# A change to a kernel

A Trainium2 kernel in raw Bass. Each change is traced through the code before it is run; then its result is given, and at the end why.

## The inputs

From the reference program:

~~~python
D_MODEL = 1024
BATCH = 1
SEQ = 512
DEPTH = 1
GRID_W = 64
CTX_LEN = 256
N_HEADS = 8
N_KV_HEADS = 2
HEAD_DIM = 64
WINDOW = 128
BLOCK = 128
ROPE_BASE = 10000.0
M_HEADS = 4
M_DIM = 128
CHUNK = 128
CONV_W = 3
ATT_WIDTH = N_HEADS * HEAD_DIM
KV_WIDTH = N_KV_HEADS * HEAD_DIM
M_WIDTH = M_HEADS * M_DIM
MIX_WIDTH = ATT_WIDTH + M_WIDTH
IN_SPLITS = (ATT_WIDTH, KV_WIDTH, KV_WIDTH, M_WIDTH, M_WIDTH, M_WIDTH, M_WIDTH, 4 * M_HEADS)
IN_COLS = sum(IN_SPLITS)
N_EXPERTS = 16
EXPERT_FF = 512
CAPACITY = 2
EPS = 1e-6
NEG = -1e30
f32 = jnp.float32
DEPTH_2 = 2
A_HEADS = 8
IDX_HEADS = 4
IDX_DIM = 64
TOPK_MAX = 256
B_HEADS = 4
B_VDIM = 2 * HEAD_DIM
D_A = A_HEADS * HEAD_DIM
D_B = B_HEADS * B_VDIM
FFN_HIDDEN = -(-8 * D_MODEL // (3 * 256)) * 256
ROPE_THETA = 10000.0
DENSE_Q_BLOCK = 128
SPARSE_Q_BLOCK = 32
POS_OFFSET_MAX = 4096
D_IN = sum(IN_WIDTHS)
_drawn_inputs = setup_inputs
def setup_inputs(seed=0):
    out = dict(first_inputs(seed))
    for name, value in second_inputs(seed + 1).items():
        if name != "x":
            out[name + "_2"] = value
    return out
def setup_inputs(seed=0):
    import zlib
    import numpy as np
    out = dict(_drawn_inputs(seed))
    spreads = {}
    factors = {'norm1_w': 6.505,
     'norm2_w': 5.445,
     'q_norm_w': 8.0,
     'k_norm_w': 8.0,
     'sink': 8.0,
     'mlstm_norm_w': 5.97,
     'a_q_norm_2': 8.0,
     'a_k_norm_2': 8.0,
     'idx_k_norm_2': 5.566,
     'b_q_norm_2': 5.604,
     'b_k_norm_2': 6.222,
     'b_subln_2': 12.657,
     'ffn_norm_2': 2.829}
    for name, (base, spread) in spreads.items():
        noise = np.random.default_rng([zlib.crc32(name.encode()), seed]).standard_normal(out[name].shape)
        drawn = base * np.exp(spread * noise) if base else spread * noise
        out[name] = __import__('jax').numpy.asarray(drawn.astype(out[name].dtype))
    for name, factor in factors.items():
        out[name] = (out[name] * factor).astype(out[name].dtype)
    return out
~~~

## The kernel

This version passes the check below. Parts that the changes do not touch are left out, as marked.

~~~python
import numpy as np
import concourse.bass as bass
from concourse import mybir
from contextlib import ExitStack
F32 = mybir.dt.float32
F32R = mybir.dt.float32r
I32 = mybir.dt.int32
ALU = mybir.AluOpType
# ... lines 9 to 14 stand in the diff
def constants():
    parts = []
    def put(name, a):
        full = np.zeros((128, a.shape[1]), np.float32)
        full[:a.shape[0]] = a
        CST[name] = (sum(p.shape[1] for p in parts), a.shape[1])
        parts.append(full)
    i = np.arange(128)
    eye = np.eye(128, dtype=np.float32)
    put("ident", eye)
    put("ones", np.ones((128, 128), np.float32))
    put("strict", (i[:, None] < i[None]).astype(np.float32))
    put("iota", np.tile(np.arange(64, dtype=np.float32), (128, 1)))
    z = np.zeros((128, 128), np.float32)
    m0 = np.where(i[None] >= i[:, None], 0, NEG)
# ... lines 30 to 38 stand in the diff
    tok = np.arange(512)
    ang = np.concatenate([(tok // 64).astype(f)[:, None] * freqs, (tok % 64).astype(f)[:, None] * freqs], 1)
    cos, sin = np.cos(ang.astype(np.float64)).astype(f), np.sin(ang.astype(np.float64)).astype(f)
    c2 = np.concatenate([cos, cos], 1).reshape(4, 128, 64).transpose(1, 0, 2).reshape(128, 256)
    s2 = np.concatenate([-sin, sin], 1).reshape(4, 128, 64).transpose(1, 0, 2).reshape(128, 256)
    put("cos1", c2)
    put("sin1", s2)
    p = np.power(10000.0, (np.arange(0, 64, 2, dtype=f) / f(64)).astype(np.float64)).astype(f)
    put("invf", np.tile(f(1) / p, (128, 1)))
    put("eps", np.full((128, 1), EPS, f))
    return np.concatenate(parts, 1).astype(f)
CONSTS = constants()
class Engine:
    def __init__(self, eng, sem):
        self.e, self.sem, self.n, self.seen = eng, sem, 0, {}
    def on(self, *after):
        for t in after:
            if t is None:
                continue
            if isinstance(t, list):
                self.on(*t)
                continue
            sem, v = t
            if self.seen.get(sem.name, 0) < v:
                self.e.wait_ge(sem, v)
                self.seen[sem.name] = v
        return self.e
    def inc(self, ins):
        self.n += 1
        ins.then_inc(self.sem, 1)
        return (self.sem, self.n)
    def last(self):
        return (self.sem, self.n)
# ... lines 72 to 77 left out
def body(nc, d, out, ctx, dump):
    def sb(name, shape, dt=F32):
        return ctx.enter_context(nc.sbuf_tensor(name, shape, dt))
    def sem(name):
        return ctx.enter_context(nc.semaphore(name))
    V = Engine(nc.vector, sem("s_v"))
    S = Engine(nc.scalar, sem("s_s"))
    G = Engine(nc.gpsimd, sem("s_g"))
    T = Engine(nc.tensor, sem("s_t"))
    Y = Engine(nc.sync, sem("s_y"))
    def dma(q, s, val, o, i, *after):
        q.on(*after).dma_start(o, i).then_inc(s, 16)
        return (s, val)
    PS = ctx.enter_context(nc.psum_tensor("PS", [128, 4096], F32))
# ... lines 92 to 96 left out
    free = Free([None] * 8)
    bk = [0]
    nb = [8]
    def bank():
        b = bk[0] % nb[0]
        while busy[b]:
            b = (b + 1) % nb[0]
        bk[0] = b + 1
        busy[b] = True
        return b
    def bank2():
        b = (bk[0] + bk[0] % 2) % nb[0]
        while busy[b] or busy[b + 1]:
            b = (b + 2) % nb[0]
        bk[0] = b + 2
        busy[b] = busy[b + 1] = True
        return b
    pend = []
    def flush(keep=0):
        while len(pend) > keep:
            pend.pop(0)()
# ... lines 118 to 126 stand in the diff
    OPL = sb("OPL", [128, 8, 512], F32R)
    RST = sb("RST", [128, 512])
    RB = sb("RB", [128, 1544])
    VT = sb("VT", [128, 256])
    MOD = sb("MOD", [128, 96])
    SM = sb("SM", [128, 512])
# ... lines 133 to 136 left out
    DN = sb("DN", [128, 2, 16])
# ... lines 138 to 140 left out
    def phase(keep, *tensors):
# ... lines 142 to 146 left out
        for (n, w, dt) in tensors:
            st = ctx.enter_context(ExitStack())
# ... lines 149 to 153 left out
    def at(o, n):
        return cur[0][:, o:o + n]
# ... lines 156 to 158 left out
    WHI, WLO = phase(0, ("WHI", NHL * 1024, F32R), ("WLO", NHL * 1024, F32R))
    RX = [None]
    wsem = [sem(f"w{i}") for i in range(NRAW + NRX)]
# ... lines 162 to 168 left out
    def plan(w, per, ncols, split, wide=False):
# ... lines 170 to 183 left out
    def start_load():
# ... lines 185 to 193 left out
        q.slot = i
        place = RAW[:, i, 0:q.kc * q.n] if i < NRAW else RX[0][:, 1024 * (i - NRAW):1024 * (i - NRAW) + q.kc * q.n]
        q.flat = place
        q.raw = place.rearrange("p (k n) -> p k n", k=q.kc)
        wcount[i] += 16
        q.d = dma(Y, wsem[i], wcount[i], q.raw, q.src.rearrange("(k p) n -> p k n", p=128), raw_free[i])
        return True
    def start_split(ahead):
# ... lines 202 to 207 left out
        w_ = 1024 if q.pad else q.kc * q.n
        if q.own:
            hi, lo = q.own
            after = None
        else:
            q.hs = nhl[0] % NHL
            nhl[0] += 1
            hi, lo = WHI[:, 1024 * q.hs:1024 * q.hs + w_], WLO[:, 1024 * q.hs:1024 * q.hs + w_]
            after = hl_free[q.hs]
        src = q.flat
        q.hi = hi.rearrange("p (k n) -> p k n", k=q.kc)
        q.lo = lo.rearrange("p (k n) -> p k n", k=q.kc)
        if q.pad:
            zero = C("lmask", 0, 128).unsqueeze(1).to_broadcast([128, 8, 128])
# ... lines 222 to 228 stand in the diff
            a = S.inc(S.on(q.d, after).activation(h_, s_, ACT.Copy))
            E = G if lo_on_pool[0] else V
            b = E.inc(E.on(a, q.d, after).tensor_tensor(l_, s_, h_.bitcast(F32), ALU.subtract))
        give(q.slot, [a, b])
        q.x = [a, b]
        return True
    def ahead(i):
        go = True
        while go:
            go = start_load()
            go = start_split(i + NHL) or go
    def take(n, kc=None):
        i = ntake[0]
        ntake[0] += 1
        ahead(i)
# ... lines 244 to 248 left out
    def used(q, tok):
        if not q.split:
            give(q.slot, tok)
        elif not q.own:
            hl_free[q.hs] = tok
    class PerK(list):
        pass
    def need(ready, k):
        return ready[k] if isinstance(ready, PerK) else ready
    def mm3(e, o, a, b, first, last):
        e.matmul(o, a[0], b[0], start=first, stop=False)
        e.matmul(o, a[0], b[1], start=False, stop=False)
        return e.matmul(o, a[1], b[0], start=False, stop=last)
    tails = []
# ... lines 263 to 268 stand in the diff
            bgq.pop(0)()
    bg_per = [0]
    def row_job(lhs, tiles, w, ncols, ready, cons):
        K = w.shape[0] // 128
        per = 2 if ncols > 256 else 4
        bs = {t: bank() for t in tiles}
        for k0 in range(0, K, per):
            p = take(ncols, per)
            for t in tiles:
                e = T.on(p.t, free[bs[t]] if k0 == 0 else None)
                for k in range(per):
                    T.on(need(ready, k0 + k))
                    mm = mm3(e, ps(bs[t], ncols), lhs(k0 + k, t), (p.hi[:, k, :], p.lo[:, k, :]),
# ... lines 282 to 329 left out
    router_piece.pad = (16, 128)
# ... lines 331 to 350 left out
        for (c0, c1) in ((0, 12), (12, 22)):
# ... lines 352 to 356 left out
    def copy(o, i, *after):
        flip[0] += 1
        if flip[0] % 2:
            return V.inc(V.on(*after).tensor_copy(o, i))
        return S.inc(S.on(*after).activation(o, i, ACT.Copy))
    def split_store(hi, lo, src, *after):
        a = S.inc(S.on(*after).activation(hi, src, ACT.Copy))
        b = V.inc(V.on(a, *after).tensor_tensor(lo, src, hi.bitcast(F32), ALU.subtract))
        return [a, b]
    def barrier():
        toks = [E.last() for E in (V, S, G, T)]
        for E in (V, S, G):
            E.on([t for t in toks if t[1]])
        return toks
    outs_n = [0]
    s_out = sem("s_out")
    def show(name, ap, tok):
        if dump is not None and name in dump:
            Y.on(tok, *[E.last() for E in (V, S, G, T) if E.n]).dma_start(dump[name], ap).then_inc(s_out, 16)
            outs_n[0] += 16
# ... lines 377 to 390 stand in the diff
    n_vr = [0]
    def vrow(name, ap, a, r):
        n = ap.shape[0]
        S.on().dma_start(vr[r:r + n, a, :], ap).then_inc(s_vr, 16)
        n_vr[0] += 16
        rows[name] = 128 * a + r
# ... lines 397 to 403 left out
    r0 = r
    r = vrow("an", d["attn_norm_2"].rearrange("a (k p) -> (a k) p", p=128), 1, 0)
    r = vrow("fn", d["ffn_norm_2"].rearrange("a (k p) -> (a k) p", p=128), 1, r)
# ... lines 407 to 412 stand in the diff
    def rb(name, ap, n):
        o = sum(rbc[k][1] for k in rbc)
        S.on().dma_start(RB[:, o:o + n], ap.partition_broadcast(128)).then_inc(s_rb, 16)
        n_rb[0] += 16
        rbc[name] = (o, n)
    def R(name, a=0, b=None):
        o, w = rbc[name]
        return RB[:, o + a:o + (w if b is None else b)]
# ... lines 421 to 431 left out
    for l in range(2):
        S.on().dma_start(at(11520 + 256 * l, 256), d["diff_lambda_2"][l].rearrange("a b -> (a b)").partition_broadcast(128))\
            .then_inc(s_rb, 16)
# ... lines 435 to 445 stand in the diff
    t = T.inc(T.e.transpose(ps(b)[:, 128:128 + r1], vr[0:r1, 1, :], ident[0:r1, 0:r1]))
    V.on(t)
    V.inc(V.e.tensor_copy(VT[:, 0:r0], ps(b)[:, 0:r0]))
    t_vt = V.inc(V.e.tensor_copy(VT[:, 128:128 + r1], ps(b)[:, 128:128 + r1]))
    free[b] = t_vt
    def vc(name, k, n=1):
        o = rows[name]
        return VT[:, o + k:o + k + n]
    LAM = SM[:, 8:16]
    lt = SM[:, 16:272]
    NSINK = SM[:, 272:280]
    t_sink = V.inc(V.on(t_rb).tensor_scalar(NSINK, R("sink"), -1.0, None, ALU.mult))
    for l in range(2):
        a4 = at(11520 + 256 * l, 256).rearrange("p (a c n) -> p a c n", a=2, c=2)
        l4 = lt[:, 0:128].rearrange("p (a n) -> p a n", a=2)
        t = V.inc(V.on(V.last()).tensor_tensor(l4, a4[:, :, 0, :], a4[:, :, 1, :], ALU.mult))
# ... lines 462 to 479 left out
    def turns(src, off, *after):
        t = V.inc(V.on(*after).tensor_scalar(kk, src, float(1 / (2 * np.pi)), off / 4.0, ALU.mult, ALU.add))
        t = V.inc(V.on(t).tensor_scalar(kk, kk, MAGIC, None, ALU.add))
        t = V.inc(V.on(t).tensor_scalar(kk, kk, MAGIC, None, ALU.subtract))
        t = V.inc(V.on(t).scalar_tensor_tensor(red, kk, -P1, src, ALU.mult, ALU.add))
        t = V.inc(V.on(t).scalar_tensor_tensor(red, kk, -P2a, red, ALU.mult, ALU.add))
        t = V.inc(V.on(t).scalar_tensor_tensor(red, kk, -P2b, red, ALU.mult, ALU.add))
        if off:
            t = V.inc(V.on(t).tensor_scalar(red, red, float(np.pi / 2), None, ALU.add))
# ... lines 489 to 494 left out
    t = S.inc(S.on(t).activation(RC2[:, :, 0:32], red, ACT.Sin))
    t_rope2 = V.inc(V.on(t).tensor_copy(RC2[:, :, 32:64], RC2[:, :, 0:32]))
# ... lines 497 to 520 stand in the diff
    tmpf = [None, None]
    class Stat:
        def __init__(self, src, N):
            self.src, self.N, self.b = src, N, bank()
        def add(self, k, ready):
            flush(1)
            N = self.N
            q = SQ[:, k % 2, 0:N]
            t = S.inc(S.on(ready, sqf[k % 2]).activation(q, self.src[:, k, :], ACT.Square))
            def do():
                e = T.on(t, free[self.b], t_c)
                self.tok = T.inc(e.matmul(ps(self.b, N), C("ones"), q, start=(k == 0), stop=(k == 7)))
                sqf[k % 2] = self.tok
            pend.append(do)
        def done(self, R_=None):
            flush()
            R_ = RST if R_ is None else R_
            t = S.inc(S.on(self.tok).activation(R_[:, 0:self.N], ps(self.b, self.N), ACT.Sqrt, bias=C("eps"),
                                                scale=1.0 / 1024))
            free[self.b] = t
            return V.inc(V.on(t).reciprocal(R_[:, 0:self.N], R_[:, 0:self.N]))
    def rstd(src, N, ready, R_=None):
        st = Stat(src, N)
        for k in range(8):
            flush(1)
            st.add(k, ready)
        return st.done(R_)
    def normed(dst, src, N, A, B, ready, tr, dfree, R_=None):
        R_ = RST if R_ is None else R_
        toks = PerK([None] * 8)
        hi, lo = dst
        tt = {}
        for s_ in range(9):
            if s_ < 8:
# ... lines 555 to 559 left out
                else:
                    a = S.inc(S.on(tt[k], dfree).activation(hi[:, k, :], TMP[:, k % 2, 0:N], ACT.Identity, bias=B(k)))
                tt[k] = [tt[k], a]
            if s_ >= 1:
                k = s_ - 1
                tmp, a = TMP[:, k % 2, 0:N], tt[k][1]
                if B is None:
                    E = G if k % 2 else V
                    b_ = E.inc(E.on(tt[k], dfree).tensor_tensor(lo[:, k, :], tmp, hi[:, k, :].bitcast(F32), ALU.subtract))
                else:
                    b_ = V.inc(V.on(tt[k], dfree).scalar_tensor_tensor(lo[:, k, :], tmp, B(k), hi[:, k, :].bitcast(F32),
                                                                       ALU.add, ALU.subtract))
                tmpf[k % 2] = [a, b_]
                toks[k] = [a, b_]
        return toks
# ... lines 575 to 582 stand in the diff
    RM = at(12032, 6144)[0:2, :]
    mb = bank()
    rmt = []
    def mod_cols(g):
        T.on(rmt[g], free[mb] if g == 0 else None)
        for j in range(4):
            m = 4 * g + j
            mm = T.e.transpose(ps(mb)[:, 2 * m:2 * m + 2], RM[:, 128 * m:128 * m + 128], ident[0:2, 0:2])
        return T.inc(mm)
    for g in range(12):
        b = bank()
        for k0 in range(0, 8, 2):
            p = take(512, 2)
            for k in range(2):
                mm = T.on(p.t, t_cs, free[b]).matmul(ps(b, 512, 2), CS[:, k0 + k, :], p.raw[:, k, :],
# ... lines 598 to 600 left out
        t = copy(RM[:, 512 * g:512 * g + 512], ps(b, 512, 2), tok)
        free[b] = t
# ... lines 603 to 608 stand in the diff
        vc("bmod", 0, 48).unsqueeze(2).to_broadcast([128, 48, 2]), ALU.add))
    free[mb] = t
    mod = MOD[:, :].rearrange("p (s k a) -> p s k a", s=6, k=8)
    AC = SM[:, 300:324].rearrange("p (a k) -> p a k", a=3)
    for i, (s, a, nm) in enumerate([(1, 0, "n1"), (1, 1, "n1"), (4, 0, "n2")]):
        t_mod = V.inc(V.on(t).scalar_tensor_tensor(AC[:, i, :], mod[:, s, :, a], 1.0, vc(nm, 0, 8), ALU.add, ALU.mult))
    show("mod", MOD[:, :], None)
    t_h = normed((OPH, OPL), XT, 512, lambda k: AC[:, 0, k:k + 1], lambda k: mod[:, 0, k, 0:1], [t_xt, t_mod], tr_x, None)
    HC = [RR1[:, 2048 * i:2048 * i + 2048].rearrange("p (k n) -> p k n", k=8) for i in range(2)]
    t_hc = normed(HC, CT, 256, lambda k: AC[:, 1, k:k + 1], lambda k: mod[:, 0, k, 1:2], [t_ct, t_mod], tr_c, None, RSC)
# ... lines 619 to 630 left out
        after = list(after) + [tabf[i]]
# ... lines 632 to 637 left out
    def norm_rope(src, nh, n0, groups, q, dst, tok, done, last_of=None):
# ... lines 639 to 646 left out
        t2 = S.inc(S.on(tq, prev).activation(s[:, 64 * n0:], q[:, 64 * n0:], ACT.Square))
# ... lines 648 to 662 left out
        def tail():
            t = V.inc(V.on(tc).reciprocal(c[:, 20 + n0:20 + nh], c[:, 10:10 + k]))
            if tb:
                t2_ = V.inc(V.on(ta, tb).tensor_tensor(s, s, m2, ALU.add))
            else:
                t2_ = ta
# ... lines 669 to 679 left out
    KT = at(12408, 1024).rearrange("p (g n) -> p g n", g=2)
    CKT = at(13432, 512).rearrange("p (g n) -> p g n", g=2)
# ... lines 682 to 688 left out
    KM = at(2048, 2048).rearrange("p (h n) -> p h n", h=4)
    CKM = at(9240, 1024).rearrange("p (h n) -> p h n", h=4)
    QO = at(17784, 2048).rearrange("p (i n) -> p i n", i=4)
    qof = [None] * 4
# ... lines 693 to 700 left out
    def turn(src, dst, n, tok, dfree=None, split=None):
# ... lines 702 to 711 left out
        free[b] = t
# ... lines 713 to 717 left out
    def cons_q(t, p, tok):
# ... lines 719 to 721 left out
        def done(c):
            def do():
                qof[i], te = turn(o, QT[:, :, 128 * t:128 * t + 128], 4, c)
                t_q.append(te)
            pend.append(do)
# ... lines 727 to 729 left out
    def cons_kv(t, p, tok):
# ... lines 731 to 733 left out
        dst = KT[:, :, 128 * t:128 * t + 128] if t < 4 else CKT[:, :, 128 * (t - 4):128 * (t - 4) + 128]
# ... lines 735 to 737 left out
        def done(c):
            c2 = V.inc(V.on(c).tensor_copy(o[:, :, 1, :], o[:, :, 0, :]))
            def do():
                qof[i], te = turn(QO[:, i, 0:256], dst, 2, c2)
                (t_k if t < 4 else t_ck).append(te)
            pend.append(do)
# ... lines 744 to 761 left out
    for n0 in range(1280, 1792, 256):
        jobs = [(j, (n0 - 1280) // 128 + j, bank(), x) for j in range(2) for x in range(2)]
        for k0 in (0, 4):
            p = take(256, 4)
            for (j, m, b, x) in jobs:
                N, src = ((512, (OPH, OPL)), (256, HC))[x]
# ... lines 768 to 772 left out
                if k0 == 4:
                    dst, toks = ((KM, t_km), (CKM, t_ckm))[x]
# ... lines 775 to 782 left out
    def cons_mv(t, p, tok):
        dst = V1[:, t] if t < 4 else CV1[:, t - 4]
        c = copy(dst[:, :, 0:128], p.rearrange("p (h e) -> p h e", h=4), tok)
# ... lines 786 to 789 left out
    def cons_mo(t, p, tok):
        c = S.inc(S.on(tok).activation(MO[:, t, :], p, ACT.Sigmoid))
        t_mo.append(c)
# ... lines 793 to 799 stand in the diff
        for k in range(8):
            mm = mm3(e, PS[:, 512 * b + o:512 * b + o + N], (p.hi[:, k, :], p.lo[:, k, :]), pair(src, k, 0, N),
                     k == 0, k == 7)
# ... lines 803 to 809 stand in the diff
    PB = AR2[:, 0:2560].rearrange("p (i n) -> p i n", i=4)
    PTB = at(15992, 1280).rearrange("p (i n) -> p i n", i=2)
# ... lines 812 to 814 left out
    class U:
        pass
    un = [0]
    def att_scores(u):
        u.b = bank() if u.n <= 512 else bank2()
        T.on(free[u.b], free[u.b + 1] if u.n > 512 else None, u.ready)
        for (c0, w, lt_, rh) in u.parts:
            mm = T.e.matmul(PS[:, 512 * u.b + c0:512 * u.b + c0 + w], lt_, rh, start=True, stop=True)
# ... lines 823 to 829 left out
        free[u.b] = t
# ... lines 831 to 843 left out
        free[b] = t
# ... lines 845 to 855 left out
    def pipeline(units, stages):
        n = len(units)
        for s in range(n + len(stages) - 1):
            for k, st in enumerate(stages):
                if 0 <= s - k < n:
                    st(units[s - k])
    units = []
    for nblk in range(4):
        for h in range(8):
# ... lines 865 to 867 left out
            lo, hi = max(0, nblk - 1), min(3, nblk + 1)
            nl = hi - lo + 1
            u.parts = [(0, 256, q_, CKT[hp:hp + 64, kv, :])]
            for j in range(0, nl, 2):
                w = min(2, nl - j) * 128
                a = 128 * (lo + j)
                u.parts.append((256 + 128 * j, w, q_, KT[hp:hp + 64, kv, a:a + w]))
            u.n = 256 + 128 * nl
            u.mask = C("cmask") if nblk == 0 else C("lmask", 0, u.n)
# ... lines 877 to 880 left out
            u.vs = [CVA[:, j, 64 * kv:64 * kv + 64] for j in range(2)] + \
                   [VA[:, lo + j, 64 * kv:64 * kv + 64] for j in range(nl)]
            u.vready = t_va
            u.h, u.blk, u.slot = h, nblk, len(units)
            units.append(u)
    a8f = [None, None]
# ... lines 887 to 892 stand in the diff
            S.on(a8f[u.blk % 2])
        att_soft(u)
        a8 = AC8[:, u.blk % 2, :]
        u.tsk = S.inc(S.on(u.tp).activation(a8[:, 16 + u.h:17 + u.h], NSINK[:, u.h:u.h + 1], ACT.Exp,
                                            bias=u.nm, scale=-1.0))
    def st3(u):
        att_turn(u, PB[:, u.j, 0:u.n], u.tp)
        pbf[u.j] = u.tt
    def st4(u):
# ... lines 902 to 905 left out
        if u.h == 7:
# ... lines 907 to 909 left out
            t = V.inc(V.on(t, u.to, yrf[i]).tensor_tensor(
                YR[:, i, :].rearrange("p (h e) -> p h e", h=8), ps(6 + i).rearrange("p (h e) -> p h e", h=8),
                a8[:, 32:40].unsqueeze(2).to_broadcast([128, 8, 64]), ALU.mult))
            free[6 + i] = t
            a8f[i] = t
            def do():
                yrf[i], te = turn(YR[:, i, :], None, 4, t,
                                   split=(OPH[:, 0:4, 128 * u.blk:128 * u.blk + 128],
                                          OPL[:, 0:4, 128 * u.blk:128 * u.blk + 128]))
                t_att.append(te)
# ... lines 920 to 937 stand in the diff
    for (src, dst, nchunk, rd, toks) in ((KM, KRW, 4, t_km, t_kr), (CKM, CKR, 2, t_ckm, t_ckr)):
        for c in range(nchunk):
            b = bank()
            T.on(free[b], rd)
            for h in range(4):
                mm = T.e.transpose(ps(b)[:, 128 * h:128 * h + 128], src[:, h, 128 * c:128 * c + 128], ident)
# ... lines 944 to 1014 stand in the diff
    t_rows = tok
    for E in (V, S, G):
# ... lines 1017 to 1029 stand in the diff
    t_wt = {}
    for h in range(4):
        b = bank()
        T.on(free[b], t_qm, t_km)
        for c in range(4):
            mm = T.e.matmul(ps(b)[:, 128 * c:128 * c + 128], KM[:, h, 128 * c:128 * c + 128],
                            QM[:, h, 128 * c:128 * c + 128], start=True, stop=True)
        t_st = T.inc(mm)
# ... lines 1038 to 1045 stand in the diff
                    (C("cmask", 384, 512) if dr else C("lmask", 256, 384)), ALU.add, ALU.min))
            free[b2] = t
            t = S.inc(S.on(t).activation(WT[:, dr, h], WT[:, dr, h], ACT.Exp))
            t = V.inc(V.on(t, t_st).scalar_tensor_tensor(
                WT[:, dr, h].rearrange("p c n -> p (c n)"), ps(b), MS, WT[:, dr, h].rearrange("p c n -> p (c n)"),
                ALU.mult, ALU.mult))
            t_wt[dr, h] = t
            rd.append(t)
        free[b] = rd
# ... lines 1055 to 1058 left out
    def scaled_k(src, w, rd):
# ... lines 1060 to 1064 left out
    for dr in range(2):
# ... lines 1066 to 1081 left out
        for dr in range(2):
# ... lines 1083 to 1123 left out
    for c in range(4):
# ... lines 1125 to 1134 left out
        _, te = turn(n.rearrange("p h e -> p (h e)"), None, 4, t,
                     split=(OPH[:, 4:8, 128 * c:128 * c + 128], OPL[:, 4:8, 128 * c:128 * c + 128]))
        t_mix.append(te)
    t_xt = []
# ... lines 1139 to 1151 left out
    st = Stat(XT, 512)
# ... lines 1153 to 1181 left out
        mm = mm3(e, ps(b), (p.hi[:, k, :], p.lo[:, k, :]), pair((OPH, OPL), k), k == 0, k == 7)
    tok = T.inc(mm)
    used(p, tok)
    t = S.inc(S.on(tok).activation(LT, ps(b, 512, 16), ACT.Copy))
    free[b] = t
# ... lines 1187 to 1190 left out
        for a, src in enumerate((OPH, OPL)):
# ... lines 1192 to 1202 left out
        mm = T.e.transpose(ps(b)[:, 16 * q:16 * q + 16], LT[:, 128 * q:128 * q + 128], ident[0:16, 0:16])
    tok = T.inc(mm)
# ... lines 1205 to 1207 left out
    free[b] = t
# ... lines 1209 to 1215 left out
        mm = T.e.transpose(PS[0:16, 512 * b + 128 * t:512 * b + 128 * t + 128], AFF[:, t, :], ident)
    t = V.inc(V.on(T.inc(mm)).tensor_copy(A16[0], PS[0:16, 512 * b:512 * b + 512]))
    free[b] = t
# ... lines 1219 to 1227 left out
        mm = T.e.transpose(ps(b)[:, 16 * q:16 * q + 16], A16[1][:, 128 * q:128 * q + 128], ident[0:16, 0:16])
    t_mk = V.inc(V.on(T.inc(mm)).tensor_copy(MK, ps(b, 64).rearrange("p (t e) -> p t e", t=4)))
    free[b] = t_mk
# ... lines 1231 to 1238 left out
    free[b] = t
# ... lines 1240 to 1263 left out
        tok = T.inc(mm)
# ... lines 1265 to 1267 left out
        free[b] = t_gc[-1]
# ... lines 1269 to 1284 left out
    def ye(g, n):
        lo = OPH if g < 4 else OPL
        return MY[:, 1024 * g + 512 * n:1024 * g + 512 * n + 512], lo[:, 2 * (g % 4) + n, :]
    AG = at(8704, 1024).rearrange("p (i n) -> p i n", i=2)
# ... lines 1289 to 1292 left out
    def gate_up(e):
# ... lines 1294 to 1311 left out
        t2 = V.inc(V.on(t).tensor_tensor(AG[:, j, :], AG[:, j, :], ps(bu_), ALU.mult))
        free[bg_], free[bu_] = t, t2
# ... lines 1314 to 1323 left out
    def down(e):
# ... lines 1325 to 1339 left out
        if i == 1:
            aef[g % 2] = tok
            for n in range(2):
                o = 512 * (yb[g] + n)
                hi, lo = ye(g, n)
# ... lines 1345 to 1360 left out
    t_xt = []
    SQ = at(0, 1024).rearrange("p (i n) -> p i n", i=2)
    sqf[0] = sqf[1] = T.last()
    st = Stat(XT, 512)
# ... lines 1365 to 1373 left out
        free[b] = t
# ... lines 1375 to 1379 left out
    for l in range(2):
        if l == 0:
            WHI, WLO = phase(0, ("WHI2", NHL * 1024, F32R), ("WLO2", NHL * 1024, F32R))
# ... lines 1383 to 1403 left out
        IQ = at(12288, 1024).rearrange("p (g n) -> p g n", g=2)
# ... lines 1405 to 1409 left out
        RL = at(16176, 1024).rearrange("p (i n) -> p i n", i=2)
        lhsx = lambda k, t: pair((OPH, OPL), k, 128 * t, 128 * t + 128)
        lo_on_pool[0] = True
        def cons_qk(wn_, dst, toks):
            tab = table(R(wn_), RC2[:, :, :], RS2[:, :, :], t_rb, t_rope2)
            def cons(t, p, tok):
# ... lines 1416 to 1418 left out
                def done(c):
                    def do():
                        qof[i], te = turn(o, dst[:, :, 128 * t:128 * t + 128], 4, c)
                        toks.append(te)
                    pend.append(do)
# ... lines 1424 to 1434 left out
        def cons_idx(t, p, tok):
# ... lines 1436 to 1440 left out
            def done(c):
                c2 = V.inc(V.on(c).tensor_copy(o[:, 320:384], o[:, 256:320]))
                def do():
                    _, te = turn(o, IQ[:, :, 128 * t:128 * t + 128], 2, c2)
                    qof[i], te2 = turn(o[:, 256:384], IK[:, :, 128 * t:128 * t + 128], 1, c2)
                    t_iq.append(te)
                    t_ik.append(te2)
                pend.append(do)
# ... lines 1449 to 1455 left out
        def index(i):
# ... lines 1457 to 1463 left out
            def head(h):
# ... lines 1465 to 1469 left out
                r_ = RL[:, h % 2, 0:n]
# ... lines 1471 to 1509 left out
        PB = at(18224, 3072).rearrange("p (i n) -> p i n", i=6)
# ... lines 1511 to 1517 left out
        units = []
# ... lines 1519 to 1543 left out
        def b2(u):
# ... lines 1545 to 1549 left out
        def b2b(u):
# ... lines 1551 to 1555 left out
            p0, p1 = PB[:, v0.j, 0:u.n], PB[:, v1.j, 0:u.n]
# ... lines 1557 to 1584 left out
        t_z = []
# ... lines 1586 to 1611 left out
        units = []
# ... lines 1613 to 1661 left out
        pipeline(all_units, [lambda u, i=i: u.st[i](u) for i in range(6)])
# ... lines 1663 to 1674 left out
        for n0 in range(0, 1024, 256):
# ... lines 1676 to 1690 left out
            for j in range(2):
# ... lines 1692 to 1694 left out
                ta = S.inc(S.on(tk[j][0], mgf[i0]).activation(MG[:, i0, :], ps(g0), ACT.Sigmoid,
                                                              bias=vc("gb", 16 * l + m)))
                tb = S.inc(S.on(tk[j][1], mgf[i1]).activation(MG[:, i1, :], ps(g1), ACT.Sigmoid,
                                                              bias=vc("gb", 16 * l + 8 + m)))
                free[g0], free[g1] = ta, tb
                ta = V.inc(V.on(ta, tk[j][2]).tensor_tensor(MG[:, i0, :], MG[:, i0, :], ps(u0), ALU.mult))
                tb = V.inc(V.on(tb, tk[j][3]).tensor_tensor(MG[:, i1, :], MG[:, i1, :], ps(u1), ALU.mult))
# ... lines 1702 to 1707 left out
        t_xt = []
        SQ = at(3072, 1024).rearrange("p (i n) -> p i n", i=2)
        sqf[0] = sqf[1] = None
        st = Stat(XT, 512)
# ... lines 1712 to 1721 left out
        t_xt = []
        for (c0, c1) in ((0, 12), (12, 22)):
# ... lines 1724 to 1749 left out
            st = Stat(XT, 512) if c0 and l == 0 else None
# ... lines 1751 to 1776 left out
def kernel(**inputs):
# ... lines 1778 to 1786 left out
    d["cst"] = nc.dram_tensor("in_cst_dram", CONSTS.shape, F32, kind="ExternalInput").ap()
# ... lines 1788 to 1791 left out
~~~

## The check

Each version is built for the chip and then run in the instruction-level simulator with its race detector on. The run must end, and the outputs must be finite and agree with the reference within bounds. A version can fail by a data race, a semaphore race, a deadlock, NaN or inf, wrong values, a read of memory that it has not written, or a refusal by the build. The simulator fills memory that was never written with NaN and refuses most reads of bytes that still belong to an earlier tile.

## Change 1, to the kernel above

~~~diff
--- before.py
+++ after.py
@@ -9,6 +9,7 @@
 ACT = mybir.ActivationFunctionType
 X = mybir.AxisListType.X
 NEG = -1e30
+WARM = (12, 12, 12)
 BG_P, BG_B, BG_A = 3, 2, 1
 EPS = 1e-6
 CST = {}
@@ -30,9 +31,9 @@
     m2 = np.where(i[None] <= i[:, None], 0, NEG)
     put("lmask", np.concatenate([z, z, m0, z, m2], 1))
     put("cmask", np.concatenate([z, z, z, m2], 1))
-    sel = np.zeros((4, 512), np.float32)
+    sel = np.zeros((36, 512), np.float32)
     for h in range(4):
-        sel[h, 128 * h:128 * h + 128] = 1
+        sel[h, 128 * h:128 * h + 128] = sel[32 + h, 128 * h:128 * h + 128] = 1
     put("sel", sel)
     f = np.float32
     freqs = np.power(10000.0, -(np.arange(16, dtype=f) / f(16)).astype(np.float64)).astype(f)
@@ -118,9 +119,9 @@
     def ps(b, n=512, m=128):
         return PS[0:m, 512 * b:512 * b + n]
     cst = sb("cst", [128, CONSTS.shape[1]])
-    def C(name, a=0, b=None, p=128):
+    def C(name, a=0, b=None, p=128, p0=0):
         o, w = CST[name]
-        return cst[0:p, o + a:o + (w if b is None else b)]
+        return cst[p0:p, o + a:o + (w if b is None else b)]
     ident = C("ident")
     XT = sb("XT", [128, 8, 512])
     OPH = sb("OPH", [128, 8, 512], F32R)
@@ -222,7 +223,9 @@
             z = G.inc(G.on(after, t_c).tensor_copy(q.hi, zero))
             z2 = G.inc(G.on().tensor_copy(q.lo, zero))
             after = [after, z, z2]
-            hi, lo, src = ([x.rearrange("p k (g n) -> p k g n", n=m)[:, :, 0:16 // g, 0:g] for (x, m, g) in (
+            hi, lo, src = ([x.rearrange("p k (b a n) -> p k b a n", a=2, b=2) if x is q.raw else
+                            x.rearrange("p k (a b n) -> p k b a n", a=2, b=2)[:, :, :, :, 0:4]
+                            for x in (q.hi, q.lo, q.raw)]) if q.pad[0] == 4 else ([x.rearrange("p k (g n) -> p k g n", n=m)[:, :, 0:16 // g, 0:g] for (x, m, g) in (
                 (q.hi, q.pad[1], q.pad[0]), (q.lo, q.pad[1], q.pad[0]), (q.raw, q.pad[0], q.pad[0]))])
         for kk_ in (range(q.kc) if q.pad else (None,)):
             h_, l_, s_ = (hi, lo, src) if kk_ is None else (hi[:, kk_], lo[:, kk_], src[:, kk_])
@@ -263,6 +266,15 @@
     def finish_tails(keep):
         while len(tails) > keep:
             tails.pop(0)()
+    def keep_warm(n):
+        if n:
+            b = bank()
+            T.on(free[b])
+            for _ in range(n):
+                T.e.matmul(ps(b), OPH[:, 0, 0:128], OPH[:, 0, :], start=True, stop=True)
+            warm_tok[0] = T.inc(T.e.matmul(ps(b), OPH[:, 0, 0:128], OPH[:, 0, :], start=True, stop=True))
+            free[b] = warm_tok[0]
+    warm_tok = [None]
     bgq = []
     def background(n):
         for _ in range(min(n, len(bgq))):
@@ -377,14 +389,10 @@
             for E in (V, S, G, T, Y):
                 E.on((s_out, outs_n[0]))
     s_c = sem("s_c")
-    t_c = dma(S, s_c, 16, cst[:, :], d["cst"])
     s_x = sem("s_x")
     AR1, RR1 = phase(2, ("AR1", 20072, F32), ("RR1", 4096, F32R))
     xr = at(0, 4096).rearrange("p (t f) -> p t f", t=4)
     cr = at(4096, 2048).rearrange("p (t f) -> p t f", t=2)
-    t_x = dma(S, s_x, 16, xr, d["x"][0].rearrange("(t p) f -> p t f", p=128))
-    s_cx = sem("s_cx")
-    t_cx = dma(S, s_cx, 16, cr, d["ctx"][0].rearrange("(t p) f -> p t f", p=128))
     s_vr = sem("s_vr")
     vr = at(8192, 256).rearrange("p (a f) -> p a f", a=2)
     rows = {}
@@ -407,6 +415,7 @@
     r = vrow("gb", d["gate_bias_2"].rearrange("a (k p) -> (a k) p", p=128), 1, r)
     r1 = r
     t_vr = (s_vr, n_vr[0])
+    t_c = dma(S, s_c, 16, cst[:, :], d["cst"])
     s_rb = sem("s_rb")
     rbc = {}
     n_rb = [0]
@@ -435,11 +444,19 @@
         n_rb[0] += 16
     t_rb = (s_rb, n_rb[0])
     s_bg = sem("s_bg")
-    bg = SM[0:4, 0:4]
+    bg = SM[0:36, 0:2]
+    t_b0 = V.inc(V.on().memset(bg, 0.0))
     with nc.allow_non_contiguous_dma(reason="a few small vectors"):
-        S.on().dma_start(bg, d["b_gates"][0].rearrange("(g h) -> h g", h=4)).then_inc(s_bg, 16)
+        for g in range(4):
+            r_ = 32 * (g // 2)
+            S.on(t_b0).dma_start(SM[r_:r_ + 4, g % 2:g % 2 + 1],
+                                 d["b_gates"][0, 4 * g:4 * g + 4].rearrange("(h a) -> h a", a=1)).then_inc(s_bg, 16)
         S.on().dma_start(pos[:, :], d["positions_2"][0].rearrange("(t p) -> p t", p=128)).then_inc(s_bg, 16)
-    t_bg = (s_bg, 32)
+    t_bg = (s_bg, 80)
+    ahead(0)
+    t_x = dma(S, s_x, 16, xr, d["x"][0].rearrange("(t p) f -> p t f", p=128), t_c)
+    s_cx = sem("s_cx")
+    t_cx = dma(S, s_cx, 16, cr, d["ctx"][0].rearrange("(t p) f -> p t f", p=128))
     b = bank()
     T.on(t_c, t_vr, free[b])
     T.e.transpose(ps(b)[:, 0:r0], vr[0:r0, 0, :], ident[0:r0, 0:r0])
@@ -497,24 +514,15 @@
     show("rc2", RC2[:, :, :], None)
     show("rs2", RS2[:, :, :], None)
     CT = at(6144, 2048).rearrange("p (k n) -> p k n", k=8)
-    t_xt = []
-    for k in range(8):
+    t_xt, t_ct = [], []
+    def columns(k, n, src, dst, rd, toks):
         b = bank()
-        T.on(free[b], t_x, t_c)
-        for j in range(4):
-            mm = T.e.transpose(ps(b)[:, 128 * j:128 * j + 128], xr[:, j, 128 * k:128 * k + 128], ident)
-        t = copy(XT[:, k, :], ps(b), T.inc(mm))
+        T.on(free[b], rd, t_c)
+        for j in range(n):
+            mm = T.e.transpose(ps(b)[:, 128 * j:128 * j + 128], src[:, j, 128 * k:128 * k + 128], ident)
+        t = copy(dst[:, k, :], ps(b, 128 * n), T.inc(mm))
         free[b] = t
-        t_xt.append(t)
-    t_ct = []
-    for k in range(8):
-        b = bank()
-        T.on(free[b], t_cx)
-        for j in range(2):
-            mm = T.e.transpose(ps(b)[:, 128 * j:128 * j + 128], cr[:, j, 128 * k:128 * k + 128], ident)
-        t = copy(CT[:, k, :], ps(b, 256), T.inc(mm))
-        free[b] = t
-        t_ct.append(t)
+        toks.append(t)
     SQ = at(8960, 1024).rearrange("p (i n) -> p i n", i=2)
     sqf = [None, None]
     TMP = at(9984, 1024).rearrange("p (i n) -> p i n", i=2)
@@ -575,8 +583,24 @@
     def pair(hl, k, a=0, b=512):
         return (hl[0][:, k, a:b], hl[1][:, k, a:b])
     RSC = at(11008, 256)
-    tr_x = rstd(XT, 512, t_xt)
-    tr_c = rstd(CT, 256, t_ct, RSC)
+    tr_x, tr_c = [], []
+    def sums(src, N, toks, R_, done):
+        st = Stat(src, N)
+        for k in range(8):
+            st.add(k, toks)
+            yield
+        done.append(st.done(R_))
+        yield
+    def early():
+        for k in range(8):
+            columns(k, 4, xr, XT, t_x, t_xt)
+            yield
+        for k in range(8):
+            columns(k, 2, cr, CT, t_cx, t_ct)
+            yield
+        yield from sums(XT, 512, t_xt, None, tr_x)
+        yield from sums(CT, 256, t_ct, RSC, tr_c)
+    steps = early()
     CS = SM[:, 284:300].rearrange("p (a k) -> p k a", a=2)
     t = S.inc(S.on(t_vt).activation(SM[:, 284:300], VT[:, rows["c"]:rows["c"] + 16], ACT.Silu))
     t_cs = t
@@ -603,6 +627,10 @@
         rmt.append(t)
         if g >= 1:
             mod_cols(g - 1)
+        for _ in range(4 if g else 0):
+            next(steps, None)
+    for _ in steps:
+        pass
     tok = mod_cols(11)
     t = V.inc(V.on(tok, t_vt).tensor_tensor(
         MOD[:, :].rearrange("p (m a) -> p m a", a=2), ps(mb, 96).rearrange("p (m a) -> p m a", a=2),
@@ -793,7 +821,7 @@
         return c
     row_job(lhsx, range(4), w_in[:, 2304:2816], 512, t_hh, cons_mo)
     p = take(16, 8)
-    GRW = at(18304, 768)
+    li, lf = at(18344, 768)[0:36, :], at(19112, 768)[0:36, :]
     b = bank2()
     e = T.on(p.t, t_hh, free[b], free[b + 1])
     for (o, N, src) in ((0, 512, (OPH, OPL)), (512, 256, HC)):
@@ -803,7 +831,8 @@
     tok = T.inc(mm)
     used(p, tok)
     flush()
-    t_g = V.inc(V.on(tok, qof).tensor_copy(GRW, PS[:, 512 * b:512 * b + 768]))
+    t_g = [V.inc(V.on(tok, qof, t_bg).tensor_scalar(o, PS[r_:r_ + 36, 512 * b:512 * b + 768], bg[:, i:i + 1], None, ALU.add))
+           for (o, r_, i) in ((li, 0, 0), (lf, 64, 1))]
     free[b] = free[b + 1] = t_g
     (AR2,) = phase(3, ("AR2", 4096, F32))
     SB = at(14712, 1280).rearrange("p (i n) -> p i n", i=2)
@@ -887,6 +916,8 @@
     t_att = []
     def st1(u):
         att_scores(u)
+        if u.slot < len(WARM):
+            keep_warm(WARM[u.slot])
     def st2(u):
         if u.h == 0:
             V.on(a8f[u.blk % 2])
@@ -920,18 +951,71 @@
             pend.append(do)
         if u.h == 2:
             flush()
+    bb, uu = AR2[0:36, 2560:3328], AR2[0:36, 3328:4096]
+    MM = RST[0:36, :]
+    GS = DN[0:36, 0, :]
+    mcol, mlast, m0, aarg = GS[:, 0:4], GS[:, 4:8], GS[:, 8:9], GS[:, 12:16]
+    t_gates = []
+    def gate_rows():
+        V.inc(V.on().memset(GS, 0.0))
+        t = V.inc(V.on(t_g).scalar_tensor_tensor(bb, lf, -1.0, lf, ALU.mult, ALU.max))
+        yield
+        t = S.inc(S.on(t).activation(uu, bb, ACT.Exp, scale=-1.0))
+        yield
+        t = S.inc(S.on(t).activation(bb, uu, ACT.Ln, bias=C("ones", 0, 1, 36)))
+        yield
+        t = V.inc(V.on(t).scalar_tensor_tensor(lf, lf, 0.0, bb, ALU.min, ALU.subtract))
+        yield
+        def rows(dr, ap, a=0, n=1):
+            x_ = ap[32 * dr:32 * dr + 4, a:a + n]
+            return x_[:, ::-1] if dr and n > 1 else x_
+        for dr in range(2):
+            for (a, n) in [(0, 128), (128, 128), (256, 128), (384, 128), (512, 256)]:
+                t = V.inc(V.on(t).tensor_tensor_scan(rows(dr, bb, a, n), rows(dr, lf, a, n),
+                                                     C("lmask", 0, n, 32 * dr + 4, 32 * dr), 0.0, ALU.add, ALU.add))
+                yield
+        t = V.inc(V.on(t).tensor_tensor(uu, li, bb, ALU.subtract))
+        yield
+        t = V.inc(V.on(t).tensor_reduce(m0, uu[:, 512:768], X, ALU.max))
+        t = V.inc(V.on(t).tensor_scalar(m0, m0, 0.0, None, ALU.max))
+        yield
+        t = V.inc(V.on(t).tensor_scalar(uu[:, 512:768], uu[:, 512:768], m0, None, ALU.subtract))
+        yield
+        for dr in range(2):
+            order = [3, 2, 1, 0] if dr else [0, 1, 2, 3]
+            bl = 512 if dr else 767
+            t = V.inc(V.on(t).tensor_tensor(rows(dr, mcol, order[0]), rows(dr, m0), rows(dr, bb, bl), ALU.add))
+            for i, c in enumerate(order):
+                t = V.inc(V.on(t).tensor_tensor_scan(rows(dr, MM, 128 * c, 128), rows(dr, uu, 128 * c, 128),
+                                                     rows(dr, uu, 128 * c, 128), rows(dr, mcol, c), ALU.max, ALU.max))
+                yield
+                z = 128 * c if dr else 128 * c + 127
+                if i < 3:
+                    t = V.inc(V.on(t).tensor_tensor(rows(dr, mcol, order[i + 1]), rows(dr, MM, z), rows(dr, bb, z), ALU.add))
+                t2_ = V.inc(V.on(t).tensor_copy(rows(dr, mlast, c), rows(dr, MM, z)))
+                t = t2_
+                yield
+        M3 = MM.rearrange("p (c n) -> p c n", c=4)
+        dec, em, w4 = li[:, 0:512], lf[:, 0:512], bb[:, 0:512]
+        t = V.inc(V.on(t).tensor_tensor(dec.rearrange("p (c n) -> p c n", c=4),
+                                        mcol.unsqueeze(2).to_broadcast([36, 4, 128]), M3, ALU.subtract))
+        yield
+        t = V.inc(V.on(t).scalar_tensor_tensor(em, bb[:, 0:512], -1.0, MM, ALU.mult, ALU.subtract))
+        yield
+        t = V.inc(V.on(t).tensor_tensor(w4.rearrange("p (c n) -> p c n", c=4),
+                                        uu[:, 0:512].rearrange("p (c n) -> p c n", c=4),
+                                        mlast.unsqueeze(2).to_broadcast([36, 4, 128]), ALU.subtract))
+        yield
+        t = V.inc(V.on(t).tensor_scalar(MM, MM, -1.0, None, ALU.mult))
+        t = V.inc(V.on(t).tensor_tensor(aarg, mcol, mlast, ALU.subtract))
+        t_gates.append(t)
+        yield
+    gsteps = gate_rows()
     nb[0] = 6
-    pipeline(units, [st1, st2, st3, st4])
+    pipeline(units, [st1, st2, st3, st4, lambda u: (next(gsteps, None), next(gsteps, None))])
     flush()
     nb[0] = 8
     barrier()
-    LI = [at(13672 + 768 * i, 768)[0:4, :] for i in range(2)]
-    LF = [at(15208 + 768 * i, 768)[0:4, :] for i in range(2)]
-    t_l = [[], []]
-    for g in range(4):
-        dst = (LI if g % 2 == 0 else LF)[g // 2]
-        c = V.inc(V.on(t_g, t_bg).tensor_scalar(dst, GRW[32 * g:32 * g + 4, :], bg[:, g:g + 1], None, ALU.add))
-        t_l[g // 2].append(c)
     KRW = at(10360, 2048).rearrange("p (c h e) -> p c h e", c=4, h=4)
     CKR = at(12408, 1024).rearrange("p (c h e) -> p c h e", c=2, h=4)
     t_kr, t_ckr = [], []
@@ -944,71 +1028,24 @@
             t = copy(dst[:, c], ps(b).rearrange("p (h e) -> p h e", h=4), T.inc(mm))
             free[b] = t
             toks.append(t)
-    ZR = at(19816, 256)[0:4, :]
-    t_z = V.inc(V.on().memset(ZR, 0.0))
-    bb, uu, w4 = at(16744, 768)[0:4, :], at(17512, 768)[0:4, :], at(18280, 512)[0:4, :]
-    MMS = [at(18792 + 512 * i, 512)[0:4, :] for i in range(2)]
-    GS = at(13608, 64)[0:4, :]
-    g_rows = []
+    for _ in gsteps:
+        pass
     cb = bank()
-    COL = at(13432, 144)
+    COL = SM[:, 324:468]
     col = lambda q, dr, c: COL[:, 32 * q + 16 * dr + 4 * c:32 * q + 16 * dr + 4 * c + 4]
     ccol = lambda dr, c: COL[:, 128 + 8 * dr + 4 * c:128 + 8 * dr + 4 * c + 4]
+    T.on(t_gates, free[cb])
     for dr in range(2):
-        li, lf = LI[dr], LF[dr]
-        MM = MMS[dr]
-        t = V.inc(V.on(t_l[dr], [g[3] for g in g_rows]).scalar_tensor_tensor(bb, lf, -1.0, lf, ALU.mult, ALU.max))
-        t = S.inc(S.on(t).activation(uu, bb, ACT.Exp, scale=-1.0))
-        t = S.inc(S.on(t).activation(bb, uu, ACT.Ln, bias=C("ones", 0, 1, 4)))
-        t = V.inc(V.on(t).scalar_tensor_tensor(lf, lf, 0.0, bb, ALU.min, ALU.subtract))
-        rev = dr == 1
-        def R_(ap, a, n):
-            s = ap[:, a:a + n]
-            return s[:, ::-1] if rev else s
-        for (a, n) in [(0, 128), (128, 128), (256, 128), (384, 128), (512, 256)]:
-            t = V.inc(V.on(t, t_z).tensor_tensor_scan(R_(bb, a, n), R_(lf, a, n), ZR[:, 0:n], 0.0, ALU.add, ALU.add))
-        t = V.inc(V.on(t).tensor_tensor(uu, li, bb, ALU.subtract))
-        mcol, mlast = GS[:, 16 * dr:16 * dr + 4], GS[:, 16 * dr + 4:16 * dr + 8]
-        m0 = GS[:, 16 * dr + 8:16 * dr + 9]
-        t = V.inc(V.on(t).tensor_reduce(m0, uu[:, 512:768], X, ALU.max))
-        t = V.inc(V.on(t).tensor_scalar(m0, m0, 0.0, None, ALU.max))
-        t = V.inc(V.on(t).tensor_scalar(uu[:, 512:768], uu[:, 512:768], m0, None, ALU.subtract))
-        order = [3, 2, 1, 0] if rev else [0, 1, 2, 3]
-        last = lambda c: 128 * c if rev else 128 * c + 127
-        bl = 512 if rev else 767
-        t = V.inc(V.on(t).tensor_tensor(mcol[:, order[0]:order[0] + 1], m0, bb[:, bl:bl + 1], ALU.add))
-        for i, c in enumerate(order):
-            t = V.inc(V.on(t).tensor_tensor_scan(R_(MM, 128 * c, 128), R_(uu, 128 * c, 128), R_(uu, 128 * c, 128),
-                                                 mcol[:, c:c + 1], ALU.max, ALU.max))
-            if i < 3:
-                nx = order[i + 1]
-                t = V.inc(V.on(t).tensor_tensor(mcol[:, nx:nx + 1], MM[:, last(c):last(c) + 1],
-                                                bb[:, last(c):last(c) + 1], ALU.add))
-        ML = MM.rearrange("p (c n) -> p c n", c=4)[:, :, (0 if rev else 127)]
-        t = V.inc(V.on(t).tensor_copy(mlast, ML))
-        M3 = MM.rearrange("p (c n) -> p c n", c=4)
-        dec = li[:, 0:512]
-        em = lf[:, 0:512]
-        t = V.inc(V.on(t).tensor_tensor(dec.rearrange("p (c n) -> p c n", c=4),
-                                        mcol.unsqueeze(2).to_broadcast([4, 4, 128]), M3, ALU.subtract))
-        t = V.inc(V.on(t).scalar_tensor_tensor(em, bb[:, 0:512], -1.0, MM, ALU.mult, ALU.subtract))
-        t = V.inc(V.on(t).tensor_tensor(w4.rearrange("p (c n) -> p c n", c=4),
-                                        uu[:, 0:512].rearrange("p (c n) -> p c n", c=4),
-                                        mlast.unsqueeze(2).to_broadcast([4, 4, 128]), ALU.subtract))
-        t = V.inc(V.on(t).tensor_scalar(MM, MM, -1.0, None, ALU.mult))
-        aarg = GS[:, 16 * dr + 12:16 * dr + 16]
-        t = V.inc(V.on(t).tensor_tensor(aarg, mcol, mlast, ALU.subtract))
-        T.on(t, free[cb])
-        for q, src in enumerate((uu, dec, em, w4)):
+        p0 = 32 * dr
+        idn = C("ident", p0, p0 + 4, p0 + 4, p0)
+        for q, src in enumerate((uu, li, lf, bb)):
             for c in range(4):
                 o = 32 * q + 16 * dr + 4 * c
-                T.e.transpose(ps(cb)[:, o:o + 4], src[:, 128 * c:128 * c + 128], ident[0:4, 0:4])
+                T.e.transpose(ps(cb)[:, o:o + 4], src[p0:p0 + 4, 128 * c:128 * c + 128], idn)
         for c in range(2):
             o = 128 + 8 * dr + 4 * c
-            mm = T.e.transpose(ps(cb)[:, o:o + 4], uu[:, 512 + 128 * c:640 + 128 * c], ident[0:4, 0:4])
-        tok = T.inc(mm)
-        g_rows.append((aarg, MM, t, tok))
-    tok = g_rows[1][3]
+            mm = T.e.transpose(ps(cb)[:, o:o + 4], uu[p0:p0 + 4, 512 + 128 * c:640 + 128 * c], idn)
+    tok = T.inc(mm)
     t = V.inc(V.on(tok).tensor_copy(COL[:, 0:32], ps(cb)[:, 0:32]))
     t2 = S.inc(S.on(tok, t).activation(COL[:, 32:144], ps(cb)[:, 32:144], ACT.Exp))
     free[cb] = [t, t2]
@@ -1017,13 +1054,14 @@
         E.on(t_rows)
     MS = 128.0 ** -0.5
     t_col = [t, V.inc(V.on(t2).tensor_scalar(COL[:, 32:64], COL[:, 32:64], MS, None, ALU.mult))]
-    AB = at(13576, 32)
+    AB = SM[:, 468:500]
     b = bank()
-    T.on(free[b], t_c)
+    T.on(free[b], t_c, t_gates)
     for dr in range(2):
         for h in range(4):
-            mm = T.on(g_rows[dr][2]).matmul(ps(b)[:, 16 * dr + 4 * h:16 * dr + 4 * h + 4],
-                                            C("sel", 128 * h, 128 * h + 128, 4), g_rows[dr][0], start=True, stop=True)
+            p0 = 32 * dr
+            mm = T.e.matmul(ps(b)[:, 16 * dr + 4 * h:16 * dr + 4 * h + 4],
+                            C("sel", 128 * h, 128 * h + 128, p0 + 4, p0), aarg[p0:p0 + 4, :], start=True, stop=True)
     t_ab = S.inc(S.on(T.inc(mm)).activation(AB, ps(b, 32), ACT.Exp))
     free[b] = t_ab
     WT = AR2[:, 0:4096].rearrange("p (d h c n) -> p d h c n", d=2, h=4, c=4)
@@ -1038,8 +1076,9 @@
         rd = []
         for dr in range(2):
             b2 = bank()
-            tok = T.inc(T.on(free[b2], g_rows[dr][2]).matmul(ps(b2), C("sel", 128 * h, 128 * h + 128, 4),
-                                                             g_rows[dr][1], start=True, stop=True))
+            p0 = 32 * dr
+            tok = T.inc(T.on(free[b2]).matmul(ps(b2), C("sel", 128 * h, 128 * h + 128, p0 + 4, p0), MM[p0:p0 + 4, :],
+                                              start=True, stop=True))
             for c in range(4):
                 t = V.inc(V.on(tok, t_col).scalar_tensor_tensor(
                     WT[:, dr, h, c, :], ps(b2)[:, 128 * c:128 * c + 128], col(0, dr, c)[:, h:h + 1],
~~~

### Trace

1. Hunks in diff order.
 - `WARM`: new constant.
 - `sel`: grows to 36 rows, with a copy at rows 32..35.
 - `C`: gains `p0`.
 - Padded split: new view for `q.pad[0] == 4`.
 - `keep_warm`: dummy matmuls from `OPH` into one bank.
 - Loads: `t_c` comes after the `vr` rows; `t_x` and `t_cx` come after `ahead(0)`.
 - `bg`: `SM[0:36, 0:2]`, a memset, four DMAs, `t_bg` = 80.
 - `columns`, `sums`, `early`: the transposes and rstd become a generator run in the modulation loop.
 - Gates: `li`, `lf` at 18344 and 19112, 36 rows.
 - `gate_rows`: both directions in rows 0..3 and 32..35, run as a fifth pipeline stage; uses `AR2[2560:4096]`, `RST`, `DN`.
 - `COL`, `AB`: move to `SM[324:500]`; transposes and `sel` matmuls start at partition 0 or 32.

2. `bg`. `t_b0` is the V memset, and `S.on(t_b0)` holds every small DMA behind it. For g = 0,1,2,3 the targets are rows 0,0,32,32 and columns 0,1,0,1. Five DMAs of 16 give 80, which is `t_bg`, so any wait on `t_bg` also covers `pos`. Rows 4..31 stay 0. Columns 0:2 stay clear of `LAM` at 8:16.

3. Loads. `t_x` waits `t_c` on the scalar queue, and `t_c` was issued earlier on the same queue with no wait, so it completes. Can `ahead(0)` meet an undefined name? The padded branch uses `t_c`, now defined above. The first pieces are the unsplit modulation weights (`p.raw`). Where `RX[0]` is set is left out.

4. Padded view. The raw columns are `(b a n)`, so group g = 2b+a. The padded columns are `(a b n)` with n = 32, so group g lands at 64a+32b: g0→0, g1→64, g2→32, g3→96. Input gates are then in output partitions 0..3 and 32..35, forget gates in 64..67 and 96..99. Both sides of the split are [128,2,2,4], three free dims after `kk_`; the Trainium skill gives a 4-D operand layout and 3-D patterns for tensor_tensor, so the view fits. The zero fill by G precedes through `after = [after, z, z2]`.

5. Gate evacuation. `PS[0:36]` and `PS[64:100]` are read, 36 partitions starting at 0 and at 64. The matmul has 128 output partitions, so all rows are written, with zero in the padding. Each output takes its own bias column: i = 0 for `li`, i = 1 for `lf`, as step 2 stored them. `li` spans 18344..19112 and `lf` 19112..19880. `QO` spans 17784..19832 and is covered by the `qof` wait. Does something live in the last 48 columns, or in 19072..19880, during attention? `SB` ends at 15992 and `PTB` at 17272; the placement of `AC8` and `YR` is left out. No printed line contradicts the new placement.

6. Early generator. Per g ≥ 1 four steps run, 44 in all; the needs are 8+8+9+9 = 34, and `for _ in steps` drains. First trip: at g = 1, `columns(0..3)` transposes `xr` into `XT`. `sums` starts after all eight `t_xt` tokens exist, since the generator body runs in sequence. Banks held at once: `mb`, one Stat bank, one short-lived bank, so `bank()` always finds one. `RM` is 12032..18176; `SQ` 8960..9984, `CT` 6144..8192 and `RSC` 11008..11264 do not meet it. `tr_x` and `tr_c` are one-token lists and `on` recurses into lists. Closed.

7. `keep_warm`. Slots 0, 1 and 2 issue 13 matmuls each. `OPH` is next written by the `turn(..., split=...)` queued at `u.h == 7`, after a later transpose; the skill's TensorE page says matmuls start and complete in program order, so that later token covers the warm reads. The bank is taken by `bank()` below 6 and its `free` is the T token. Nobody reads the result. Closed.

8. `gate_rows`, first trips. The memset of `GS` takes a V count; its first dependent (`m0`) waits a later V count. `bb = max(-lf, lf)` over 36 rows waits `t_g`; S Exp into `uu`, S Ln into `bb`, then V forms log-sigmoid in `lf`. Every op waits on its predecessor's token, including V on itself, which the Vector page's warning about same-engine reads demands. The scans add `C("lmask", 0, n, ...)`; its first 256 columns are z, and n is at most 256, so it replaces `ZR`. Both SBUF inputs start in the same quadrant, 0 or 32.

9. Middle and last trips. For dr = 0, `order[0]` = 0: mcol0 = m0+bb[767], scan into `MM`, z = 127, mcol1 = MM[127]+bb[127], `mlast` copied. For dr = 1, c = 3, z = 384, reversed scan, `bl` = 512. These match the old formulas. Yields: 4+10+1+2+16+4 = 37; 32 units × 2 = 64 exceeds that, and `for _ in gsteps` follows. `em` reads `bb` before `w4` overwrites it. `uu` has read `li` before `dec` overwrites it.

10. Unwritten bytes? Rows 4..31: `li` and `lf` hold 0, `bb` and `uu` were written over 36 rows, `GS` was memset, `MM` is `RST`, which `done` wrote on all 128 partitions. Finite, and never transposed.

11. Reuse. `PB` ends at 2560, where `bb` begins. `WT` later covers `AR2[0:4096]`; its first V write waits a T token later than the transposes reading `uu` and `bb`. `RST` is rewritten by a later `Stat.done` behind T tokens. `aarg` in `DN` is read by T for `AB`; the later `DN` writers are left out. Other users of `SM[324:500]` are left out too.

12. Row tiles. Transposes for dr = 0 start at partition 0 and those for dr = 1 at partition 32, all into bank `cb`, with no wait between; the `AB` matmuls do the same in bank `b`. Is this a conflict? The PSUM page says two row tiles must not access one bank at once and warns of error 1004 or wrong sums on silicon. This is a real hazard on the chip. The instructions share one in-order queue and write disjoint columns, so as a memory-order question no bytes are accessed twice; whether the detector counts same-engine row tiles as a conflict is not settled by any printed line. The `MM` matmuls take a bank each from `bank()` and wait for its `free` token, so they are clear.

13. Operands there: `C("ident", p0, p0+4, p0+4, p0)` is the 4×4 identity on rows 32..35, matching the start of `src`. `sel` rows 32..35 hold the same pattern. `T.on(t_gates, ...)` holds both groups behind the last gate op. Values agree.

14. Weighing: data flow, tokens, shapes and indices close. The riskiest new access is the back-to-back writing of one bank from two row tiles (step 12); in value it closes on disjoint columns and one T queue. Second is the unseen layout around 19072..19880. The forecast is a pass, with a PSUM conflict as the main alternative.

Verdict before the run: it passes the check (chance of passing: 66 in 100).

### Result

The version failed with a data race.

~~~text
PsumBankConflict: PSUM bank conflict (core 0): PE WRITE(PS) and the earlier PE WRITE(PS) both use PSUM bank 0, partitions 0-31, and nothing orders them: the earlier instruction is PE instruction #1519 and engine PE is only synchronized with PE instructions through #1473. PSUM collision: two Tensor Engine matmuls from different row tiles (stationary operands at SBUF partitions 0 and 32, tiling mode 32x128) write the same PSUM bank quadrant (partitions 0-127 and 0-127) without ordering. The PE array runs different row tiles of one tiling mode concurrently; on trn2 this is NRT error 1004 (PSUM_COLLISION) at 4 or more fp32 columns per matmul and silently wrong sums at 1-2 columns.
Prior Instruction I-3356 :  PE Matmult out=[dt.float32@PS_set+132:[[4096, 128], [1, 4]]] in=[dt.float32@cst_set:[[2657, 4], [1, 4]], dt.float32@AR2_set+3968:[[4096, 4], [1, 128]]] start_tensor_calc=True stop_tensor_calc=True is_transpose=True tile_size=(32, 128) tile_position=(0, 0) 
Current Instruction I-3357 :  PE Matmult out=[dt.float32@PS_set+16:[[4096, 128], [1, 4]]] in=[dt.float32@cst_set+85056:[[2657, 4], [1, 4]], dt.float32@AR2_set+134400:[[4096, 4], [1, 128]]] start_tensor_calc=True stop_tensor_calc=True is_transpose=True tile_size=(32, 128) tile_position=(32, 0) 
~~~

## Trying a fix

Step 12 found this: I-3356 is the last `dr` = 0 transpose (`PS` column 132) and I-3357 the first of `dr` = 1 (column 16), both in bank 0. A counted wait must separate the row tiles, likewise for `AB`; waiting keeps one bank per group.

~~~diff
--- before.py
+++ after.py
@@ -1046,5 +1046,6 @@
             o = 128 + 8 * dr + 4 * c
             mm = T.e.transpose(ps(cb)[:, o:o + 4], uu[p0:p0 + 4, 512 + 128 * c:640 + 128 * c], idn)
-    tok = T.inc(mm)
+        tok = T.inc(mm)
+        T.on(tok)
     t = V.inc(V.on(tok).tensor_copy(COL[:, 0:32], ps(cb)[:, 0:32]))
     t2 = S.inc(S.on(tok, t).activation(COL[:, 32:144], ps(cb)[:, 32:144], ACT.Exp))
@@ -1063,5 +1064,7 @@
             mm = T.e.matmul(ps(b)[:, 16 * dr + 4 * h:16 * dr + 4 * h + 4],
                             C("sel", 128 * h, 128 * h + 128, p0 + 4, p0), aarg[p0:p0 + 4, :], start=True, stop=True)
-    t_ab = S.inc(S.on(T.inc(mm)).activation(AB, ps(b, 32), ACT.Exp))
+        tok = T.inc(mm)
+        T.on(tok)
+    t_ab = S.inc(S.on(tok).activation(AB, ps(b, 32), ACT.Exp))
     free[b] = t_ab
     WT = AR2[:, 0:4096].rearrange("p (d h c n) -> p d h c n", d=2, h=4, c=4)
~~~

Each `dr` = 0 group now ends in an increment that the tensor queue waits for before `dr` = 1 starts, in bank `cb` and in the `AB` bank. The increment is on an instruction ahead of its wait, so no deadlock arises, and `Engine.inc` keeps later counts consistent. The remaining risk is a fault the stop hid: later users of `SM[324:500]`, `RST` or `DN` in left-out lines. A pass is much likelier. Chance of passing: 85 in 100.

The patched version passed the check.

The pass confirms the cause: the check accepts both row tiles in one bank once a counted wait separates them; the patched version was not run on a chip. This cures the fault and keeps the partition-32 layout, giving up any overlap of the two groups. "must separate" is too strong, since separate banks would also do. The `T.on(tok)` after `dr` = 1 is not needed for this fault. The `AB` wait is right by the same rule but was not tested alone.

## Why change 1 failed

The Trainium skill's PSUM page decides the case: TensorE writes from different row tiles of one tiling mode must not meet in one bank and quadrant without ordering, whichever columns they use. Before the change the gate rows and `GS` lay in partitions 0..3 for both directions, so these transposes and the `AB` matmuls used one row tile. A chip would be harmed: each instruction writes four fp32 columns, enough for the error.

The trace in hindsight. Step 12 found the hazard, called it real on the chip, and left open only whether the check counts it; neither "one in-order queue" nor "disjoint columns" removes it. The Trainium skill's TensorE page says that matmuls in different row groups overlap even though they start and end in order, and the collision is counted by bank and quadrant. `p0 = 32 * dr` and the single bank `cb` showed the whole case. Step 14 is the false step: it named this the riskiest access, yet held that the tokens close and forecast a pass on "disjoint columns and one T queue".

Step 12's second site is real by the same rule: the `AB` matmuls bring `aarg[p0:p0 + 4, :]` of both directions into one bank `b`. The first run stopped before reaching it, and the patched version puts a wait there too. The recounts in steps 2, 6, 7 and 9 hold.

To carry over. When matmuls or transposes read operands in different row tiles (a 32-row tile may start at partition 0, 32, 64 or 96), check that no two row tiles of one tiling mode write the same PSUM bank and quadrant without a semaphore wait or an explicit drain between; queue order and disjoint columns do not suffice.
